# A change to a kernel

A Trainium2 kernel in raw Bass. Each change is traced through the code before it is run; then its result is given, and at the end why.

## The inputs

From the reference program:

~~~python
D_MODEL = 1024
BATCH = 1
SEQ = 512
DEPTH = 2
CHUNK = 64
N_MIXERS = 2
N_MLSTM = (DEPTH + 1) // 2
N_RGLRU = DEPTH // 2
ML_HEADS = 8
ML_QK_DIM = D_MODEL // 2 // ML_HEADS
ML_V_DIM = D_MODEL // ML_HEADS
ML_QK = ML_HEADS * ML_QK_DIM
ML_V = ML_HEADS * ML_V_DIM
ML_IN = 2 * ML_QK + 2 * ML_V + 2 * ML_HEADS
GATE_CAP = 15.0
ML_M_INIT = -1e30
LRU_WIDTH = D_MODEL
LRU_BLOCKS = 4
LRU_BLOCK = LRU_WIDTH // LRU_BLOCKS
CONV_WIDTH = 4
LRU_C = 8.0
_FF_RAW = -(-8 * D_MODEL // 3)
D_FF = -(-_FF_RAW // 256) * 256
EPS = 1e-6
kernel_name = "hybrid_mlstm_rglru_trunk"
~~~

The reference program's inputs, by name, type and shape:

~~~text
x: float32 [1, 512, 1024]
ml_w_in: float32 [1, 1024, 3088]
ml_b_if: float32 [1, 16]
ml_head_norm: float32 [1, 1024]
ml_w_out: float32 [1, 1024, 1024]
lru_w_in: float32 [1, 1024, 2048]
lru_conv_w: float32 [1, 4, 1024]
lru_conv_b: float32 [1, 1024]
lru_w_gate_a: float32 [1, 4, 256, 256]
lru_b_gate_a: float32 [1, 1024]
lru_w_gate_x: float32 [1, 4, 256, 256]
lru_b_gate_x: float32 [1, 1024]
lru_lambda: float32 [1, 1024]
lru_w_out: float32 [1, 1024, 1024]
norm_pre_mix: float32 [2, 1024]
norm_post_mix: float32 [2, 1024]
norm_pre_ffn: float32 [2, 1024]
norm_post_ffn: float32 [2, 1024]
ffn_w_gate: float32 [2, 1024, 2816]
ffn_w_up: float32 [2, 1024, 2816]
ffn_w_down: float32 [2, 2816, 1024]
~~~

## The kernel

This version passes the check below. Parts that the changes do not touch are left out, as marked.

~~~python
from contextlib import ExitStack
import numpy as np
import concourse.bass as bass
import concourse.mybir as mybir
F32 = mybir.dt.float32
F32R = mybir.dt.float32r
ALU = mybir.AluOpType
ACT = mybir.ActivationFunctionType
P = 128
D = 1024
S = 512
KT = D // P
TT = S // P
HALF = S // 2
HEADS = 8
DK = 64
DV = 128
QK = HEADS * DK
VW = HEADS * DV
GATE_CAP = 15.0
LRU_C = 8.0
CONV = 4
FF = 2816
FT = FF // P
EPS = 1e-6
NEG = -1e30
BC = 256
FP = FF // BC
DKT = FT // 2
N_Q, N_K, N_V, N_O = 0, 2, 4, 8
N_MLOUT = 12
N_UP0 = 16
N_DOWN0 = N_UP0 + 2 * FP
N_U = N_DOWN0 + 2 * KT
N_GB0 = N_U + 4
N_GA, N_GX = N_GB0 + 1, N_GB0 + 2
N_GB1 = N_GX + 1
N_RGOUT = N_GB1 + 3
N_UP1 = N_RGOUT + 4
N_DOWN1 = N_UP1 + 2 * FP
N_END = N_DOWN1 + 2 * KT
V_PREMIX, V_POSTMIX, V_PREFFN, V_POSTFFN, V_HEAD, V_CONVW, V_CONVB, V_LAM, V_BA = (
    0, 16, 32, 48, 64, 72, 104, 112, 120)
# ... lines 44 to 46 left out
RESULT_BANKS = [(0, 3), (4, 6), (1, 2), (0, 3)]
def build(nc, a, out):
    ctx = ExitStack()
    with ctx:
        free = [-(-nc.sbuf_base // 64) * 64]
        def sb(name, shape, dt=F32):
            size = int(np.prod(shape[1:])) * 4
            t = nc.alloc_sbuf_tensor_at(name, shape, dt, offset=free[0])
            free[0] += -(-size // 32) * 32
            return t
        vt = sb("vt", [P, P])
        vx = sb("vx", [P, KT])
        ident = sb("ident", [P, P])
        ones = sb("ones", [P, P])
        small = sb("small", [P, 32])
        expo = sb("expo", [P, 8])
        bif = sb("bif", [P, 2])
        h = sb("h", [P, KT, S])
        xs_at = free[0]
        xsh = sb("xsh", [P, KT, S], F32R)
        xsl = sb("xsl", [P, KT, S], F32R)
        y = sb("y", [P, KT, S])
        raw = [sb(f"raw{s}", [P, 2048]) for s in range(2)]
        wh = [sb(f"wh{s}", [P, 2048], F32R) for s in range(2)]
        wl = [sb(f"wl{s}", [P, 2048], F32R) for s in range(2)]
# ... lines 72 to 75 left out
        sil = sb("sil", [P, 2, S])
# ... lines 77 to 80 left out
        assert free[0] <= nc.sbuf_usable_end, (free[0], nc.sbuf_usable_end)
# ... lines 82 to 88 stand in the diff
        ct = sb("ct", [P, TT, HEADS])
        emt = sb("emt", [P, TT, HEADS])
        mask = sb("mask", [P, P])
# ... lines 92 to 101 stand in the diff
        xin = sb("xin", [P, TT, D])
        vrow = sb("vrow", [P, P])
        vrow2 = sb("vrow2", [KT, P])
# ... lines 105 to 113 stand in the diff
        at_uch = free[0]
# ... lines 115 to 117 left out
        sgi = sb("sgi", [P, 2, S])
        lamc = sb("lamc", [P, 6, KT])
        assert free[0] <= end, (free[0], end)
        free[0] = at_uch
        la = sb("la", [P, KT, S])
        lt = sb("lt", [P, KT, S])
        free[0] = xs_at
        outT = sb("outT", [P, TT, D])
        bank = [ctx.enter_context(nc.psum_tensor(f"bank{i}", [P, 512], F32))[:, :] for i in range(8)]
        M = bank[:4]
        SUM = bank[4:6]
        ROW = bank[6:8]
        def sem(name):
            return ctx.enter_context(nc.semaphore(name))
        x_in = [sem(f"x_in{j}") for j in range(TT)]
        vec_in = sem("vec_in")
        gw_in = sem("gw_in")
        stored = sem("stored")
        raw_in = [sem("raw_in0"), sem("raw_in1")]
        hi_done = sem("hi_done")
        lo_done = sem("lo_done")
        w_used = sem("w_used")
        consts = sem("consts")
        cz = sem("cz")
        vT_done = sem("vT_done")
        v_ready = sem("v_ready")
        xT_done = sem("xT_done")
        hx_v = sem("hx_v")
# ... lines 146 to 164 left out
        xh = sem("xh")
        xl_v = sem("xl_v")
        xl_p = sem("xl_p")
# ... lines 168 to 173 left out
        in_done = sem("in_done")
        in_v = sem("in_v")
        in_a = sem("in_a")
        gates_mm = sem("gates_mm")
        g_a = sem("g_a")
        g_v = sem("g_v")
        gT = sem("gT")
        gT_out = sem("gT_out")
        mrow = sem("mrow")
        msk = sem("msk")
        decs = sem("decs")
        score = sem("score")
        ptd = sem("ptd")
        pv = sem("pv")
        nsq = sem("nsq")
        dens = sem("dens")
        mroot = sem("mroot")
        nscd = sem("nscd")
# ... lines 192 to 198 stand in the diff
        conv = sem("conv")
        uh = sem("uh")
        ul = sem("ul")
        gb_done = sem("gb_done")
        gb_out = sem("gb_out")
        ga_done = sem("ga_done")
        ga_out = sem("ga_out")
# ... lines 206 to 209 left out
        roots = sem("roots")
# ... lines 211 to 217 stand in the diff
        oc_v = sem("oc_v")
        oc_a = sem("oc_a")
        block = ctx.enter_context(nc.Block())
        def kview(t, c=BC):
            n = KT if c == BC else DKT
            return t[:, 0:n * c].rearrange("p (k c) -> p k c", c=c)
        def rows(w):
            return w.rearrange("(k p) c -> p k c", p=P)
        w_in = rows(a["ml_w_in"][0])
# ... lines 227 to 240 left out
        def in_ready(i):
            if i < 2:
                return in_done, i + 1
            if i < 4:
                return w_used, i - 1
            b = (i - 4) // 2
            return (in_done, 3 + b) if i % 2 == 0 else (w_used, N_K + b + 1)
        def u_ready(i):
# ... lines 249 to 253 left out
            return (u_done, 3 + b) if i % 2 == 0 else (w_used, N_U + 3 + b)
# ... lines 255 to 261 stand in the diff
                return (gate_done, up_done)[b], FP * layer + 1 + j
            return w_used, nu + 2 * j + b + 1
# ... lines 264 to 267 left out
        def _(sp):
            def load(n, src, c=BC, slot=None, wait=None, landed=None):
                s = n % 2 if slot is None else slot
                if wait is None:
                    wait = n - 1 if n >= 2 else None
                if wait is not None:
                    sp.wait_ge(lo_done, wait)
                sp.dma_start(kview(raw[s], c), src).then_inc(raw_in[s], 16)
# ... lines 276 to 282 stand in the diff
            def ffn(layer, nu, nd):
                wg, wu = rows(a["ffn_w_gate"][layer]), rows(a["ffn_w_up"][layer])
                wd = rows(a["ffn_w_down"][layer])
                with sp.Fori(0, FP) as j:
                    load(0, wg[:, :, bass.ds(j * BC, BC)], slot=0, wait=nu + 2 * j - 1)
                    load(1, wu[:, :, bass.ds(j * BC, BC)], slot=1, wait=nu + 2 * j)
                with sp.Fori(0, KT) as m:
                    load(0, wd[:, 0:DKT, bass.ds(m * P, P)], c=P, slot=0, wait=nd + 2 * m - 1)
                    load(1, wd[:, DKT:FT, bass.ds(m * P, P)], c=P, slot=1, wait=nd + 2 * m)
# ... lines 292 to 309 left out
        def _(act):
            def hi(n, c=2048, slot=None, landed=None, used=None):
                s = n % 2 if slot is None else slot
                act.wait_ge(raw_in[s], 16 * (n // 2 + 1) if landed is None else landed)
                if used is None:
                    used = n - 1 if n >= 2 else None
                if used is not None:
                    act.wait_ge(w_used, used)
                act.activation(wh[s][:, 0:c], raw[s][:, 0:c], ACT.Copy).then_inc(hi_done, 1)
# ... lines 319 to 375 left out
            def boundary(bd, lst, n):
# ... lines 377 to 382 left out
                hi(n + 1)
# ... lines 384 to 407 stand in the diff
                               ACT.Square, accum_out=small[:, 16 + j:17 + j]).then_inc(xsum, 1)
# ... lines 409 to 423 left out
            act.activation(gl_[0:8, :], gy[0:8, :], ACT.Ln).then_inc(g_a, 1)
            act.wait_ge(g_a, 3)
            act.activation(gi[0:8, :], gl_[0:8, :], ACT.Exp, scale=-1.0).then_inc(g_a, 1)
# ... lines 427 to 451 stand in the diff
                if t >= 2:
                    act.wait_ge(dens, t - 1)
                for j in range(TT):
                    src = ROW[j // 2][:, (j % 2) * (DV + 1):(j % 2) * (DV + 1) + DV]
# ... lines 456 to 472 stand in the diff
            hi(15)
# ... lines 474 to 509 left out
            def gelu(g, b0):
                for m in range(2):
                    act.wait_ge(*gb_ready(g, m))
                    act.activation(gel[:, 2 * g + m, :], bank[b0 + m][:, :], ACT.Gelu_apprx_tanh).then_inc(gb_out, 1)
            gelu(0, 0)
# ... lines 515 to 528 stand in the diff
            act.wait_ge(ga_out, 2 * KT)
# ... lines 530 to 535 left out
            for g in range(1, 4):
                gelu(g, [None, 0, 2, 0][g])
                if g == 1:
# ... lines 539 to 548 stand in the diff
            hi(N_RGOUT + 3)
# ... lines 550 to 552 left out
            for j in range(TT):
                act.wait_ge(oT, 2 * j + 2)
# ... lines 555 to 565 stand in the diff
            def ysq(bd, q):
# ... lines 567 to 569 left out
            def residual(bd, q):
                for k in range(KT):
# ... lines 572 to 577 stand in the diff
                    t = slice(q * HALF, (q + 1) * HALF)
                    pool.tensor_tensor(xsl[:, k, t], y[:, k, t], xsh[:, k, t].bitcast(F32),
                                       ALU.subtract).then_inc(xl_p, 1)
            def boundary(bd):
# ... lines 582 to 585 left out
                xs_lo(bd + 1, 0)
# ... lines 587 to 599 stand in the diff
            pool.memset(ones[:, :], 1.0).then_inc(consts, 1)
            pool.memset(expo[:, :], -0.5).then_inc(consts, 1)
# ... lines 602 to 605 left out
            pool.affine_select(out=ident[:, :], in_=ident[:, :], compare_op=ALU.not_equal, fill=1.0, base=0,
                               pattern=[[-1, P]], channel_multiplier=1).then_inc(consts, 1)
            pool.affine_select(out=mask[:, :], in_=mask[:, :], compare_op=ALU.is_ge, fill=NEG, base=0,
# ... lines 609 to 666 stand in the diff
                dve.wait_ge(wait, at)
# ... lines 668 to 707 left out
            def boundary(bd, lst, n, g_post, g_pre):
# ... lines 709 to 725 left out
                scale_y(bd, 1, g_post)
# ... lines 727 to 733 stand in the diff
                    up = bank[2 * q + 1][:, :].rearrange("p (m t) -> p m t", m=2)
# ... lines 735 to 742 left out
                    dve.wait_ge(act_h, n)
# ... lines 744 to 751 stand in the diff
                        dve.wait_ge(silu, n)
# ... lines 753 to 756 left out
                        dve.wait_ge(prod_done, n)
# ... lines 758 to 799 stand in the diff
            dve.tensor_scalar(gy[0:G, :], ge[0:G, :], 1.0, None, ALU.add).then_inc(g_v, 1)
# ... lines 801 to 812 left out
            dve.tensor_tensor_scan(out=gm[0:G, :], data0=glf[0:G, :], data1=gli[0:G, :], initial=NEG,
                                   op0=ALU.add, op1=ALU.max).then_inc(g_v, 1)
# ... lines 815 to 823 stand in the diff
            for i in range(8, 16):
                dve.wait_ge(*in_ready(i))
                blk, b = (i - 8) // 2, (i - 8) % 2
                for j in range(2):
# ... lines 828 to 848 stand in the diff
                if t >= 2:
                    dve.wait_ge(nscd, t - 1)
                d = den[:, t % 2]
                for b in range(2):
                    src = ROW[b][:, 0:2 * (DV + 1)].rearrange("p (j c) -> p j c", j=2)[:, :, DV]
# ... lines 854 to 862 left out
            def normalise(t):
# ... lines 864 to 866 left out
                for j in range(TT):
                    src = ROW[j // 2][:, (j % 2) * (DV + 1):(j % 2) * (DV + 1) + DV]
                    last = dve.tensor_scalar(nsc[t % 2][:, j, :], src, den[:, t % 2, 3, j:j + 1], None, ALU.mult)
# ... lines 870 to 896 stand in the diff
# ... lines 897 to 900 left out
            def convolve(k, ready):
                dve.wait_ge(u_out, ready)
                for j in range(CONV - 1):
                    if j:
                        dve.wait_ge(conv, 3 * k + j)
                    w = V_CONVW + j * KT + k
# ... lines 907 to 913 stand in the diff
                                     op0=ALU.add, op1=ALU.subtract).then_inc(upz, 1)
# ... lines 915 to 921 left out
# ... lines 922 to 931 stand in the diff
# ... lines 932 to 934 left out
            for m in range(KT):
# ... lines 936 to 939 left out
                dve.tensor_tensor_scan(out=y[:, m, :], data0=la[:, m, :], data1=uc[:, m, :], initial=0.0,
                                       op0=ALU.mult, op1=ALU.add).then_inc(rsq, 1)
# ... lines 942 to 952 stand in the diff
            scale_y(3, 0, V_POSTFFN + KT)
# ... lines 954 to 963 left out
        def _(pe):
            def products(dst, sh, sl, mh, ml, first, last):
                pe.matmul(dst, sh, mh, start=first, stop=False)
                pe.matmul(dst, sh, ml, start=False, stop=False)
                return pe.matmul(dst, sl, mh, start=False, stop=last)
            def split_block(n, mm, dst, t0, nt, ready=None):
                s = n % 2
                for k in range(KT):
                    if ready is not None:
                        ready(k)
                    c = slice(mm * P, (mm + 1) * P)
                    last = products(dst, kview(wh[s])[:, k, c], kview(wl[s])[:, k, c],
                                    xsh[:, k, t0:t0 + nt], xsl[:, k, t0:t0 + nt], k == 0, k == KT - 1)
                return last
            def full_block(n, banks, done, waits=None, ready=None):
                pe.wait_ge(lo_done, n + 1)
                for mm in range(2):
                    if waits is not None:
                        waits(mm)
                    last = split_block(n, mm, banks[mm], 0, S, ready if mm == 0 else None)
                    last.then_inc(w_used if mm else done, 1)
# ... lines 985 to 1002 left out
            def row_h(p, q):
# ... lines 1004 to 1009 stand in the diff
# ... lines 1010 to 1038 left out
            def out_proj(bd, n, ready):
                base = items_before[bd]
                full_block(n, [M[0], M[1]], item_done, ready=ready)
                full_block(n + 1, [M[2], M[3]], item_done)
                for b in range(2):
                    pe.wait_ge(lo_done, n + 3 + b)
                    pe.wait_ge(item_out, base + b + 1)
                    for mm in range(2):
                        last = split_block(n + 2 + b, mm, M[b][:, mm * HALF:(mm + 1) * HALF], 0, HALF)
                    last.then_inc(item_done, 1)
                for b in range(2):
                    pe.wait_ge(item_out, base + b + 3)
                    for mm in range(2):
                        last = split_block(n + 2 + b, mm, M[2 + b][:, mm * HALF:(mm + 1) * HALF], HALF, HALF)
                        if b == 0 and mm == 0:
                            sum_y_a(bd)
                    last.then_inc(w_used, 1)
                    if b == 0:
                        row_y(bd, 0)
                sum_h(bd, 0)
                sum_y_b(bd)
                row_h(bd + 1, 0)
# ... lines 1061 to 1067 left out
            def ffn(layer, nu, nd):
# ... lines 1069 to 1111 left out
                if layer == 0:
# ... lines 1113 to 1134 stand in the diff
                last = pe.matmul(SUM[0][0:40, :], gw[:, k, :], y[:, k, :], start=(k == 0), stop=(k == KT - 1))
            last.then_inc(gates_mm, 1)
            for b in range(2):
                full_block(N_K + b, [M[2 * b], M[2 * b + 1]], in_done,
                           waits=lambda mm, b=b: pe.wait_ge(in_v, 2 * b + mm + 1))
# ... lines 1140 to 1146 left out
            for b in range(4):
                n = N_V + b
                pe.wait_ge(lo_done, n + 1)
                for bb in range(2):
                    i = 8 + 2 * b + bb
                    pe.wait_ge(in_v, i - 3)
                    for j in range(2):
                        for k in range(KT):
                            t = slice((2 * bb + j) * P, (2 * bb + j + 1) * P)
                            last = products(M[i % 4][:, j * 256:(j + 1) * 256], xsh[:, k, t], xsl[:, k, t],
# ... lines 1157 to 1177 stand in the diff
                pe.wait_ge(ptd, t + 1)
# ... lines 1179 to 1186 left out
            def turn(t):
                pe.wait_ge(nscd, t + 1)
                if t:
                    pe.wait_ge(ym, t)
# ... lines 1191 to 1221 stand in the diff
                def bank_read(mm, b=b):
                    if b == 1:
                        pe.wait_ge(ga_out, 16)
# ... lines 1225 to 1233 stand in the diff
                if q == 1:
# ... lines 1235 to 1266 left out
~~~

## The check

Each version is built for the chip and then run in the instruction-level simulator with its race detector on. The run must end, and the outputs must be finite and agree with the reference within bounds. A version can fail by a data race, a semaphore race, a deadlock, NaN or inf, wrong values, a read of memory that it has not written, or a refusal by the build. The simulator fills memory that was never written with NaN and refuses most reads of bytes that still belong to an earlier tile.

## Change 1, to the kernel above

~~~diff
--- before.py
+++ after.py
@@ -82,7 +82,7 @@
         end = free[0]
         free[0] = region
         qT = sb("qT", [P, QK // P, S])
-        kT = sb("kT", [P, QK // P, S])
+        kT = sb("kT", [P, HEADS, S])
         v = sb("v", [P, TT, HEADS, DV + 1])
         sigo = sb("sigo", [P, KT, S])
         z = sb("z", [HEADS, S])
@@ -92,10 +92,9 @@
         sel = sb("sel", [HEADS, HEADS, P])
         early = free[0]
         masked = [sb(f"masked{i}", [P, TT, P]) for i in range(2)]
-        dec = [sb(f"dec{i}", [P, 1280]) for i in range(2)]
+        dec = sb("dec", [P, 1280])
         pt = [sb(f"pt{i}", [P, 1280]) for i in range(2)]
         nsc = [sb(f"nsc{i}", [P, TT, DV]) for i in range(2)]
-        ymix = [sb(f"ymix{i}", [P, S]) for i in range(2)]
         den = sb("den", [P, 2, 4, TT])
         assert free[0] <= end, (free[0], end)
         free[0] = early
@@ -105,9 +104,10 @@
         gw = sb("gw", [P, KT, 40])
         assert free[0] <= end
         free[0] = early
-        tg, ge, gy, gl_, gd, gi, gli, glf, gB, gm, gc, gem, gz = (
-            sb(f"g{i}", [40, S]) for i in range(13))
-        assert free[0] <= end + 0
+        ge, gy, gl_, gd, gi, gli, glf, gB, gm, gc, gem, gz = (
+            sb(f"g{i}", [40, S]) for i in range(12))
+        tg = sil[0:40, 0, :]
+        assert free[0] <= end
         free[0] = region
         upad = sb("upad", [P, KT, CONV - 1 + S + 1])
         uc = sb("uc", [P, KT, S])
@@ -192,7 +192,9 @@
         nT = sem("nT")
         ym = sem("ym")
         ymh = sem("ymh")
-        yml = sem("yml")
+        yml_v = sem("yml_v")
+        yml_p = sem("yml_p")
+        kz = sem("kz")
         u_done = sem("u_done")
         u_out = sem("u_out")
         upz = sem("upz")
@@ -211,7 +213,8 @@
         den_step = sem("den_step")
         ry = sem("ry")
         ryh = sem("ryh")
-        ryl = sem("ryl")
+        ryl_v = sem("ryl_v")
+        ryl_p = sem("ryl_p")
         lam_a = sem("lam_a")
         lam_v = sem("lam_v")
         oT = sem("oT")
@@ -255,7 +258,7 @@
         def gb_ready(g, m):
             return (gb_done, g + 1) if m == 0 else (w_used, N_GB0 + 1 if g == 0 else N_GB1 + g)
         def ga_ready(m, g):
-            return (ga_done, 2 * m + g + 1) if m < KT - 1 else (w_used, N_GA + g + 1)
+            return (ga_done, (KT - 1) * g + m + 1) if m < KT - 1 else (w_used, N_GA + g + 1)
         def gate_ready(layer, b, j, m):
             nu = (N_UP0, N_UP1)[layer]
             if m == 0:
@@ -276,7 +279,27 @@
             x = a["x"][0].rearrange("(j p) d -> p j d", p=P)
             for j in range(TT):
                 sp.dma_start(xin[:, j, :], x[:, j, :]).then_inc(x_in[j], 16)
-            for n in range(12):
+            load(0, w_in[:, :, 0:BC])
+            def vec(ap, row, n):
+                sp.dma_start(vrow[row:row + n, :], ap).then_inc(vec_in, 16)
+            vec(a["norm_pre_mix"].rearrange("l (k p) -> (l k) p", p=P), V_PREMIX, 16)
+            vec(a["norm_post_mix"].rearrange("l (k p) -> (l k) p", p=P), V_POSTMIX, 16)
+            vec(a["norm_pre_ffn"].rearrange("l (k p) -> (l k) p", p=P), V_PREFFN, 16)
+            vec(a["norm_post_ffn"].rearrange("l (k p) -> (l k) p", p=P), V_POSTFFN, 16)
+            vec(a["ml_head_norm"].rearrange("l (k p) -> (l k) p", p=P), V_HEAD, 8)
+            vec(a["lru_conv_w"].rearrange("l j (k p) -> (l j k) p", p=P), V_CONVW, 32)
+            vec(a["lru_conv_b"].rearrange("l (k p) -> (l k) p", p=P), V_CONVB, 8)
+            vec(a["lru_lambda"].rearrange("l (k p) -> (l k) p", p=P), V_LAM, 8)
+            vec(a["lru_b_gate_a"].rearrange("l (k p) -> (l k) p", p=P), V_BA, 8)
+            sp.dma_start(vrow2[:, :], a["lru_b_gate_x"].rearrange("l (k p) -> (l k) p", p=P)).then_inc(vec_in, 16)
+            load(1, w_in[:, :, BC:2 * BC])
+            sp.wait_ge(cz, 2)
+            gcol = 2 * QK + 2 * VW
+            sp.dma_start(gw[:, :, 0:8], w_in[:, :, gcol:gcol + 8]).then_inc(gw_in, 16)
+            sp.dma_start(gw[:, :, 32:40], w_in[:, :, gcol + 8:gcol + 16]).then_inc(gw_in, 16)
+            sp.dma_start(bif[0:8, 0:1], a["ml_b_if"][0, 0:8].rearrange("(p o) -> p o", o=1)).then_inc(gw_in, 16)
+            sp.dma_start(bif[32:40, 0:1], a["ml_b_if"][0, 8:16].rearrange("(p o) -> p o", o=1)).then_inc(gw_in, 16)
+            for n in range(2, 12):
                 load(n, w_in[:, :, n * BC:(n + 1) * BC])
             for n in range(4):
                 load(N_MLOUT + n, w_mlout[:, :, n * BC:(n + 1) * BC])
@@ -384,24 +407,6 @@
                 xs_hi(bd + 1, 0)
                 squares_h(bd, 1)
                 xs_hi(bd + 1, 1)
-            def vec(ap, row, n):
-                act.dma_start(vrow[row:row + n, :], ap).then_inc(vec_in, 16)
-            vec(a["norm_pre_mix"].rearrange("l (k p) -> (l k) p", p=P), V_PREMIX, 16)
-            vec(a["norm_post_mix"].rearrange("l (k p) -> (l k) p", p=P), V_POSTMIX, 16)
-            vec(a["norm_pre_ffn"].rearrange("l (k p) -> (l k) p", p=P), V_PREFFN, 16)
-            vec(a["norm_post_ffn"].rearrange("l (k p) -> (l k) p", p=P), V_POSTFFN, 16)
-            vec(a["ml_head_norm"].rearrange("l (k p) -> (l k) p", p=P), V_HEAD, 8)
-            vec(a["lru_conv_w"].rearrange("l j (k p) -> (l j k) p", p=P), V_CONVW, 32)
-            vec(a["lru_conv_b"].rearrange("l (k p) -> (l k) p", p=P), V_CONVB, 8)
-            vec(a["lru_lambda"].rearrange("l (k p) -> (l k) p", p=P), V_LAM, 8)
-            vec(a["lru_b_gate_a"].rearrange("l (k p) -> (l k) p", p=P), V_BA, 8)
-            act.dma_start(vrow2[:, :], a["lru_b_gate_x"].rearrange("l (k p) -> (l k) p", p=P)).then_inc(vec_in, 16)
-            act.wait_ge(cz, 2)
-            gcol = 2 * QK + 2 * VW
-            act.dma_start(gw[:, :, 0:8], w_in[:, :, gcol:gcol + 8]).then_inc(gw_in, 16)
-            act.dma_start(gw[:, :, 32:40], w_in[:, :, gcol + 8:gcol + 16]).then_inc(gw_in, 16)
-            act.dma_start(bif[0:8, 0:1], a["ml_b_if"][0, 0:8].rearrange("(p o) -> p o", o=1)).then_inc(gw_in, 16)
-            act.dma_start(bif[32:40, 0:1], a["ml_b_if"][0, 8:16].rearrange("(p o) -> p o", o=1)).then_inc(gw_in, 16)
             for j in range(TT):
                 act.wait_ge(x_in[j], 16)
                 act.activation(y[:, 2 * j:2 * j + 2, :], xin[:, j, :].rearrange("p (a t) -> p a t", a=2),
@@ -427,25 +432,19 @@
             hi(4)
             act.wait_ge(g_v, 5)
             act.activation(gem[0:8, :], gm[0:8, :], ACT.Exp, scale=-2.0).then_inc(g_a, 1)
-            for n in range(5, 12):
+            for n in range(5, 10):
                 hi(n)
-            for i in range(8):
-                if i == 2:
-                    hi(12)
-                act.wait_ge(*in_ready(16 + i))
-                act.activation(sigo[:, i, :], bank[i % 4][:, :], ACT.Sigmoid).then_inc(in_a, 1)
-            hi(13)
             OFF = [0, 512, 1024, 896]
             def decays(t):
                 act.wait_ge(msk, t + 1)
-                if t >= 2:
-                    act.wait_ge(ptd, t - 1)
+                if t:
+                    act.wait_ge(ptd, t)
                 for i in range(TT):
-                    act.activation(dec[t % 2][:, OFF[i]:OFF[i] + P], masked[t % 2][:, i, :], ACT.Exp,
+                    act.activation(dec[:, OFF[i]:OFF[i] + P], masked[t % 2][:, i, :], ACT.Exp,
                                    bias=ct[:, i, t:t + 1])
                 for i in range(TT - 1):
-                    last = act.activation(dec[t % 2][:, OFF[i] + P:OFF[i] + S - P * i],
-                                          SUM[t % 2][:, (i + 1) * P:S], ACT.Exp, bias=ct[:, i, t:t + 1])
+                    last = act.activation(dec[:, OFF[i] + P:OFF[i] + S - P * i],
+                                          SUM[0][:, (i + 1) * P:S], ACT.Exp, bias=ct[:, i, t:t + 1])
                 last.then_inc(decs, 1)
             def square_nums(t):
                 act.wait_ge(pv, t + 1)
@@ -456,17 +455,25 @@
                     last = act.activation(hsq[:, j, 0:DV], src, ACT.Square, scale=float(DV) ** -0.5,
                                           accum_out=den[:, t % 2, 0, j:j + 1])
                 last.then_inc(nsq, 1)
+            def out_gate(t):
+                act.wait_ge(*in_ready(16 + t))
+                act.activation(sigo[:, t, :], SUM[1], ACT.Sigmoid).then_inc(in_a, 1)
             def mix_hi(t):
                 act.wait_ge(ym, t + 1)
-                act.activation(xsh[:, t, :], ymix[t % 2][:, :], ACT.Copy).then_inc(ymh, 1)
+                act.activation(xsh[:, t, :], y[:, t, :], ACT.Copy).then_inc(ymh, 1)
             act.wait_ge(gT_out, 1)
-            for t in range(HEADS + 2):
-                if t < HEADS:
-                    decays(t)
-                if 1 <= t <= HEADS:
+            for t in range(HEADS):
+                decays(t)
+                if t >= 1:
                     square_nums(t - 1)
-                if t >= 2:
-                    mix_hi(t - 2)
+                if t in (2, 4, 6):
+                    hi(9 + t // 2)
+                out_gate(t)
+            square_nums(HEADS - 1)
+            for t in range(HEADS):
+                mix_hi(t)
+                if t == HEADS - 3:
+                    hi(13)
             items(0, [0, 1], ITEMS_OUT)
             hi(14)
             items(0, [2, 3], ITEMS_OUT)
@@ -515,14 +522,15 @@
             hi(N_GX)
             for m in range(KT):
                 act.wait_ge(*ga_ready(m, 0))
-                act.activation(y[:, m, :], bank[2 + 2 * (m % 2)][:, :], ACT.Sigmoid,
+                act.activation(y[:, m, :], bank[2 + m % 2][:, :], ACT.Sigmoid,
                                bias=vt[:, V_BA + m:V_BA + m + 1]).then_inc(ga_out, 1)
+            hi(N_GB1)
+            for m in range(KT):
                 act.wait_ge(*ga_ready(m, 1))
                 if m >= 2:
                     act.wait_ge(iu, m - 1)
-                act.activation(sgi[:, m % 2, :], bank[3 + 2 * (m % 2)][:, :], ACT.Sigmoid,
+                act.activation(sgi[:, m % 2, :], bank[2 + m % 2][:, :], ACT.Sigmoid,
                                bias=vx[:, m:m + 1]).then_inc(ga_out, 1)
-            hi(N_GB1)
             hi(N_GB1 + 1)
             act.wait_ge(lam_v, 3)
             act.wait_ge(w_used, N_GX + 1)
@@ -539,10 +547,10 @@
                     hi(N_GB1 + 2)
                 if g == 2:
                     hi(N_RGOUT)
-            hi(N_RGOUT + 1)
             for m in range(KT):
                 act.wait_ge(ry, m + 1)
                 act.activation(xsh[:, m, :], lt[:, m, :], ACT.Copy).then_inc(ryh, 1)
+            hi(N_RGOUT + 1)
             items(2, [0, 1], ITEMS_OUT)
             hi(N_RGOUT + 2)
             items(2, [2, 3], ITEMS_OUT)
@@ -555,11 +563,6 @@
                 act.activation(outT[:, j, 512:1024], bank[RESULT_BANKS[j][1]][:, :], ACT.Copy).then_inc(oc_a, 1)
         @block.gpsimd
         def _(pool):
-            def lo(n, c=2048, slot=None, count=None):
-                s = n % 2 if slot is None else slot
-                pool.wait_ge(hi_done, n + 1 if count is None else count)
-                pool.tensor_tensor(wl[s][:, 0:c], raw[s][:, 0:c], wh[s][:, 0:c].bitcast(F32),
-                                   ALU.subtract).then_inc(lo_done, 1)
             def root(dst, src, n, mean, mean_at, done):
                 pool.wait_ge(mean, mean_at)
                 pool.tensor_tensor(dst, src, expo[:, 0:n], ALU.pow).then_inc(done, 1)
@@ -572,6 +575,11 @@
                     pool.wait_ge(yscaled, 16 * bd + 8 * q + k + 1)
                     t = slice(q * HALF, (q + 1) * HALF)
                     pool.tensor_tensor(h[:, k, t], h[:, k, t], y[:, k, t], ALU.add).then_inc(h_up, 1)
+            def mix_lo(hi_at, src, done):
+                for k in range(1, KT, 2):
+                    pool.wait_ge(hi_at, k + 1)
+                    pool.tensor_tensor(xsl[:, k, :], src[:, k, :], xsh[:, k, :].bitcast(F32),
+                                       ALU.subtract).then_inc(done, 1)
             def xs_lo(p, q):
                 for k in range(1, KT, 2):
                     pool.wait_ge(xh, 16 * p + 8 * q + k + 1)
@@ -587,13 +595,6 @@
                 residual(bd, 1)
                 hsqr(bd + 1, 1)
                 xs_lo(bd + 1, 1)
-            def ffn(nu, nd):
-                with pool.Fori(1, FP) as j:
-                    lo(0, slot=0, count=nu + 2 * j + 1)
-                    lo(1, slot=1, count=nu + 2 * j + 2)
-                with pool.Fori(0, KT) as m:
-                    lo(0, DKT * P, slot=0, count=nd + 2 * m + 1)
-                    lo(1, DKT * P, slot=1, count=nd + 2 * m + 2)
             pool.memset(gw[:, :, :], 0.0).then_inc(cz, 1)
             pool.memset(bif[:, :], 0.0).then_inc(cz, 1)
             pool.memset(ident[:, :], 0.0).then_inc(consts, 1)
@@ -609,58 +610,46 @@
                                pattern=[[1, P]], channel_multiplier=-1).then_inc(consts, 1)
             pool.affine_select(out=sel[:, :, :], in_=sel[:, :, :], compare_op=ALU.not_equal, fill=1.0, base=0,
                                pattern=[[-1, HEADS], [0, P]], channel_multiplier=1).then_inc(consts, 1)
-            lo(0)
             hsqr(0, 0)
             hsqr(0, 1)
             xs_lo(0, 0)
-            lo(1)
             xs_lo(0, 1)
-            for n in range(2, 14):
-                lo(n)
-            for t in range(HEADS + 2):
-                if 1 <= t <= HEADS:
-                    pool.wait_ge(dens, t)
-                    pool.tensor_tensor(den[:, (t - 1) % 2, 3, :], den[:, (t - 1) % 2, 2, :], expo[:, 0:TT],
-                                       ALU.pow).then_inc(mroot, 1)
-                if t >= 2:
-                    pool.wait_ge(ymh, t - 1)
-                    pool.tensor_tensor(xsl[:, t - 2, :], ymix[t % 2][:, :], xsh[:, t - 2, :].bitcast(F32),
-                                       ALU.subtract).then_inc(yml, 1)
-            lo(14)
-            lo(15)
+            pool.wait_ge(xl_p, 8)
+            for e in range(2):
+                if e:
+                    pool.wait_ge(kz, 1)
+                o = DK * (1 - e)
+                pool.memset(kT[o:o + DK, e:HEADS:2, :], 0.0).then_inc(kz, 1)
+            pool.wait_ge(kz, 2)
+            for t in range(HEADS):
+                pool.wait_ge(dens, t + 1)
+                pool.tensor_tensor(den[:, t % 2, 3, :], den[:, t % 2, 2, :], expo[:, 0:TT],
+                                   ALU.pow).then_inc(mroot, 1)
+            mix_lo(ymh, y, yml_p)
             boundary(0)
-            ffn(N_UP0, N_DOWN0)
             boundary(1)
-            lo(N_U + 2)
-            lo(N_U + 3)
             def u_lo(k):
                 pool.wait_ge(uh, k + 1)
                 pool.tensor_tensor(ucl[:, k, :], uc[:, k, :], uch[:, k, :].bitcast(F32), ALU.subtract).then_inc(ul, 1)
-            for k in range(4):
+            for k in range(KT):
                 u_lo(k)
-            lo(N_GB0)
-            lo(N_GA)
-            for k in range(4, 8):
-                u_lo(k)
-            for n in range(N_GX, N_RGOUT + 2):
-                lo(n)
-            for m in range(KT):
-                pool.wait_ge(ryh, m + 1)
-                pool.tensor_tensor(xsl[:, m, :], lt[:, m, :], xsh[:, m, :].bitcast(F32), ALU.subtract).then_inc(ryl, 1)
-            lo(N_RGOUT + 2)
-            lo(N_RGOUT + 3)
+            mix_lo(ryh, lt, ryl_p)
             boundary(2)
-            ffn(N_UP1, N_DOWN1)
             ysq(3, 0)
             residual(3, 0)
             ysq(3, 1)
             residual(3, 1)
         @block.vector
         def _(dve):
-            def lo(n):
-                s = n % 2
-                dve.wait_ge(hi_done, n + 1)
-                dve.tensor_tensor(wl[s][:, :], raw[s][:, :], wh[s][:, :].bitcast(F32), ALU.subtract).then_inc(lo_done, 1)
+            def lo(n, c=2048, slot=None, count=None):
+                s = n % 2 if slot is None else slot
+                dve.wait_ge(hi_done, n + 1 if count is None else count)
+                dve.tensor_tensor(wl[s][:, 0:c], raw[s][:, 0:c], wh[s][:, 0:c].bitcast(F32),
+                                  ALU.subtract).then_inc(lo_done, 1)
+            def mix_lo(k, hi_at, src, done):
+                dve.wait_ge(hi_at, k + 1)
+                dve.tensor_tensor(xsl[:, k, :], src[:, k, :], xsh[:, k, :].bitcast(F32),
+                                  ALU.subtract).then_inc(done, 1)
             def mean(dst, src, done):
                 dve.tensor_scalar(dst, src, 1.0 / D, EPS, ALU.mult, ALU.add).then_inc(done, 1)
             def to_diag(col, wait, at, done, free, free_at):
@@ -727,7 +716,7 @@
                 hmeans(bd, 1)
                 to_diag(14, hroot, 2 * bd + 4, hdiag, yrow, 2 * bd + 2)
                 xs_build(bd + 1, 1, g_pre)
-            def ffn(layer):
+            def ffn(layer, nu, nd):
                 base = 22 * layer
                 def half(q):
                     t = slice(q * HALF, (q + 1) * HALF)
@@ -744,8 +733,11 @@
                     dve.tensor_tensor(actl[:, 0:2, t], prod[:, :, 0:HALF], acth[:, 0:2, t].bitcast(F32),
                                       ALU.subtract).then_inc(act_l, 1)
                 half(0)
+                lo(nu + 2)
                 half(1)
+                lo(nu + 3)
                 with dve.Fori(1, FP) as j:
+                    lo(0, slot=0, count=nu + 3 + 2 * j)
                     for m in range(2):
                         n = base + 2 * j + m + 1
                         dve.wait_ge(*gate_ready(layer, 1, j, m))
@@ -758,42 +750,51 @@
                         dve.tensor_copy(dst_h, prod[:, m, :]).then_inc(act_h, 1)
                         dve.wait_ge(act_h, n)
                         dve.tensor_tensor(dst_l, prod[:, m, :], dst_h.bitcast(F32), ALU.subtract).then_inc(act_l, 1)
+                    lo(0, slot=1, count=nu + 4 + 2 * j)
                 bd = 2 * layer + 1
                 clear_acc(bd)
+                c = DKT * P
                 with dve.Fori(0, 6) as m:
+                    lo(0, c, slot=0, count=nd + 3 + 2 * m)
+                    lo(0, c, slot=1, count=nd + 4 + 2 * m)
                     dve.wait_ge(item_out, items_before[bd] + 1 + m)
                     dve.wait_ge(item_acc, accs_before[bd] + 1 + m)
                     dve.tensor_tensor(accy[:, :], accy[:, :], sqy[:, :], ALU.add).then_inc(item_acc, 1)
+                lo(nd + 14, c)
+                lo(nd + 15, c)
                 accumulate(bd, 6, ITEMS_DOWN)
-            dve.wait_ge(vT_done, 1)
-            dve.tensor_copy(vt[:, :], ROW[0][:, 0:P])
-            dve.tensor_copy(vx[:, :], ROW[0][:, P:P + KT]).then_inc(v_ready, 1)
-            dve.wait_ge(v_ready, 1)
-            for k in range(0, 6, 2):
+            for k in range(0, KT, 2):
                 dve.wait_ge(xT_done, k + 1)
                 dve.tensor_copy(h[:, k, :], bank[k][:, :]).then_inc(hx_v, 1)
-            dve.wait_ge(xT_done, 7)
-            dve.tensor_copy(h[:, 6, :], bank[6][:, :]).then_inc(hx_v, 1)
             for q in range(2):
                 dve.wait_ge(xsum, 2 * q + 2)
                 mean(small[:, 8 + 2 * q:10 + 2 * q], small[:, 16 + 2 * q:18 + 2 * q], hmean)
-            dve.wait_ge(gw_in, 64)
-            dve.tensor_scalar(bif[0:40, 1:2], bif[0:40, 0:1], 1.0 / GATE_CAP, None, ALU.mult).then_inc(g_v, 1)
+            dve.wait_ge(vT_done, 1)
+            dve.tensor_copy(vt[:, :], bank[0][:, 0:P])
+            dve.tensor_copy(vx[:, :], bank[0][:, P:P + KT]).then_inc(v_ready, 1)
+            dve.wait_ge(v_ready, 1)
+            lo(0)
             dve.wait_ge(consts, 9)
             dve.wait_ge(hx_a, 4)
             dve.wait_ge(hx_v, 4)
             to_diag(12, hroot, 1, hdiag, None, 0)
             xs_build(0, 0, V_PREMIX)
+            lo(1)
             to_diag(14, hroot, 2, hdiag, hrow, 1)
             xs_build(0, 1, V_PREMIX)
+            dve.wait_ge(gw_in, 64)
+            dve.tensor_scalar(bif[0:40, 1:2], bif[0:40, 0:1], 1.0 / GATE_CAP, None, ALU.mult).then_inc(g_v, 1)
             def q_out(i):
                 dve.wait_ge(*in_ready(i))
                 q, m0 = i // 2, 2 * (i % 2)
                 dve.tensor_scalar(qT[:, m0:m0 + 2, q * HALF:(q + 1) * HALF],
                                   bank[i][:, :].rearrange("p (m t) -> p m t", m=2), float(DK) ** -0.5, None,
                                   ALU.mult).then_inc(in_v, 1)
-            for i in range(4):
+            for i in range(3):
                 q_out(i)
+            lo(2)
+            q_out(3)
+            lo(3)
             G = HEADS
             dve.wait_ge(g_a, 2)
             dve.tensor_scalar(gli[0:G, :], tg[0:G, :], GATE_CAP, None, ALU.mult)
@@ -815,9 +816,15 @@
             dve.wait_ge(g_v, 5)
             dve.tensor_tensor(z[:, :], gB[0:G, :], gm[0:G, :], ALU.subtract)
             dve.tensor_tensor(gc[0:G, :], gli[0:G, :], gB[0:G, :], ALU.subtract).then_inc(g_v, 1)
+            dve.wait_ge(kz, 2)
             for i in range(4, 8):
                 dve.wait_ge(*in_ready(i))
-                dve.tensor_copy(kT[:, i - 4, :], bank[i - 4][:, :]).then_inc(in_v, 1)
+                for e in range(2):
+                    p = slice(DK * e, DK * (e + 1))
+                    last = dve.tensor_copy(kT[p, 2 * (i - 4) + e, :], bank[i - 4][p, :])
+                last.then_inc(in_v, 1)
+                if i % 2:
+                    lo(4 + (i - 5) // 2)
             dve.wait_ge(gT, 3)
             dve.tensor_copy(ct[:, :, :], SUM[1][:, 0:32].rearrange("p (j h) -> p j h", j=TT))
             dve.tensor_copy(emt[:, :, :], SUM[1][:, 32:64].rearrange("p (j h) -> p j h", j=TT)).then_inc(gT_out, 1)
@@ -828,21 +835,23 @@
                     last = dve.tensor_copy(v[:, 2 * b + j, 2 * blk:2 * blk + 2, 0:DV],
                                            bank[i % 4][:, j * 256:(j + 1) * 256].rearrange("p (h d) -> p h d", h=2))
                 last.then_inc(in_v, 1)
+                if b:
+                    lo(6 + blk)
             OFF = [0, 512, 1024, 896]
             def add_mask(t):
                 dve.wait_ge(mrow, t + 1)
                 if t >= 2:
                     dve.wait_ge(decs, t - 1)
-                dve.tensor_tensor(masked[t % 2][:, :, :], SUM[t % 2][:, :].rearrange("p (j l) -> p j l", j=TT),
+                dve.tensor_tensor(masked[t % 2][:, :, :], SUM[0][:, :].rearrange("p (j l) -> p j l", j=TT),
                                   mask[:, None, :].to_broadcast([P, TT, P]), ALU.add).then_inc(msk, 1)
             def weigh(t):
                 dve.wait_ge(decs, t + 1)
                 dve.wait_ge(score, t + 1)
                 if t >= 2:
                     dve.wait_ge(pv, t - 1)
-                dve.tensor_tensor(pt[t % 2][:, 0:512], dec[t % 2][:, 0:512], M[0][:, :], ALU.mult)
-                dve.tensor_tensor(pt[t % 2][:, 512:1024], dec[t % 2][:, 512:1024], M[1][:, :], ALU.mult)
-                dve.tensor_tensor(pt[t % 2][:, 1024:1280], dec[t % 2][:, 1024:1280], M[2][:, 0:256],
+                dve.tensor_tensor(pt[t % 2][:, 0:512], dec[:, 0:512], M[0][:, :], ALU.mult)
+                dve.tensor_tensor(pt[t % 2][:, 512:1024], dec[:, 512:1024], M[1][:, :], ALU.mult)
+                dve.tensor_tensor(pt[t % 2][:, 1024:1280], dec[:, 1024:1280], M[2][:, 0:256],
                                   ALU.mult).then_inc(ptd, 1)
             def denominators(t):
                 dve.wait_ge(nsq, t + 1)
@@ -870,27 +879,31 @@
                 last.then_inc(nscd, 1)
             def gate_out(t):
                 dve.wait_ge(nT, t + 1)
-                if t == 0:
-                    dve.wait_ge(in_a, 8)
-                if t >= 2:
-                    dve.wait_ge(yml, t - 1)
-                dve.scalar_tensor_tensor(out=ymix[t % 2][:, :], in0=M[3][:, :], scalar=vt[:, V_HEAD + t:V_HEAD + t + 1],
+                dve.wait_ge(in_a, t + 1)
+                dve.scalar_tensor_tensor(out=y[:, t, :], in0=M[3][:, :], scalar=vt[:, V_HEAD + t:V_HEAD + t + 1],
                                          in1=sigo[:, t, :], op0=ALU.mult, op1=ALU.mult).then_inc(ym, 1)
             for t in range(HEADS + 2):
                 if t < HEADS:
                     add_mask(t)
+                    weigh(t)
                 if 1 <= t <= HEADS:
                     denominators(t - 1)
                     normalise(t - 1)
-                if t < HEADS:
-                    weigh(t)
+                if t in (2, 4, 6):
+                    lo(9 + t // 2)
                 if t >= 2:
                     gate_out(t - 2)
+            for k in (0, 2, 4):
+                mix_lo(k, ymh, y, yml_v)
+            mix_lo(6, ymh, y, yml_v)
+            lo(13)
             clear_acc(0)
             for i in range(4):
+                if i % 2:
+                    lo(14 + i // 2)
                 accumulate(0, i, ITEMS_OUT)
             boundary(0, ITEMS_OUT, N_UP0, V_POSTMIX, V_PREFFN)
-            ffn(0)
+            ffn(0, N_UP0, N_DOWN0)
             boundary(1, ITEMS_DOWN, N_U, V_POSTFFN, V_PREMIX + KT)
             dve.scalar_tensor_tensor(out=lamc[:, 0, :], in0=vt[:, V_LAM:V_LAM + KT], scalar=-1.0,
                                      in1=vt[:, V_LAM:V_LAM + KT], op0=ALU.mult, op1=ALU.max).then_inc(lam_v, 1)
@@ -907,7 +920,14 @@
                     dve.scalar_tensor_tensor(out=uc[:, k, :], in0=upad[:, k, j:j + S], scalar=vt[:, w:w + 1],
                                              in1=uc[:, k, :], op0=ALU.mult, op1=ALU.add).then_inc(conv, 1)
             for k in range(KT):
+                if k == 1:
+                    lo(N_U + 2)
+                if k == 3:
+                    lo(N_U + 3)
+                if k == 6:
+                    lo(N_GB0)
                 convolve(k, 3 if k < 2 else 4 if k < 4 else k + 1)
+            lo(N_GA)
             dve.wait_ge(lam_a, 2)
             dve.reciprocal(lamc[:, 4, :], lamc[:, 2, :])
             dve.scalar_tensor_tensor(out=lamc[:, 5, :], in0=lamc[:, 2, :], scalar=-1.0, in1=lamc[:, 1, :],
@@ -922,10 +942,14 @@
             dve.wait_ge(upz, 5)
             dve.tensor_scalar(lamc[:, 4, :], lamc[:, 2, :], LRU_C, None, ALU.mult)
             dve.tensor_scalar(lamc[:, 5, :], lamc[:, 2, :], -LRU_C, None, ALU.mult).then_inc(lam_v, 1)
+            lo(N_GX)
             for m in range(KT):
-                dve.wait_ge(ga_out, 2 * m + 2)
+                if m == 2:
+                    lo(N_GB1)
+                dve.wait_ge(ga_out, KT + m + 1)
                 dve.wait_ge(ul, m + 1)
                 dve.tensor_tensor(uc[:, m, :], uc[:, m, :], sgi[:, m % 2, :], ALU.mult).then_inc(iu, 1)
+            lo(N_GB1 + 1)
             for m in range(KT):
                 dve.wait_ge(ab, m + 1)
                 dve.tensor_tensor(y[:, m, :], la[:, m, :], la[:, m, :], ALU.mult).then_inc(rsq, 1)
@@ -942,11 +966,20 @@
                 dve.wait_ge(rsq, KT + 2 * m + 2)
                 dve.wait_ge(gb_out, m + 1)
                 dve.tensor_tensor(lt[:, m, :], y[:, m, :], gel[:, m, :], ALU.mult).then_inc(ry, 1)
+                if m == 3:
+                    lo(N_GB1 + 2)
+                if m == 5:
+                    lo(N_RGOUT)
+            for k in range(0, KT, 2):
+                mix_lo(k, ryh, lt, ryl_v)
+            lo(N_RGOUT + 1)
             clear_acc(2)
             for i in range(4):
+                if i % 2:
+                    lo(N_RGOUT + 2 + i // 2)
                 accumulate(2, i, ITEMS_OUT)
             boundary(2, ITEMS_OUT, N_UP1, V_POSTMIX + KT, V_PREFFN + KT)
-            ffn(1)
+            ffn(1, N_UP1, N_DOWN1)
             accumulate(3, 7, ITEMS_DOWN)
             ymeans(3, 0)
             to_diag(4, yroot, 7, ydiag, hrow, 8)
@@ -1004,6 +1037,8 @@
                 pe.wait_ge(hdiag, 2 * p + q + 1)
                 pe.matmul(ROW[q][:, HALF:S], ones[:, :], diag[:, :, :].rearrange("p a t -> p (a t)"),
                           start=True, stop=True).then_inc(hrow, 1)
+            def mix_ready(even, odd):
+                return lambda k: pe.wait_ge(odd if k % 2 else even, k // 2 + 1)
             def xs_ready(p, q):
                 def ready(k):
                     if k % 2 == 0:
@@ -1113,22 +1148,22 @@
                     sum_h(bd, 0)
                     sum_y_b(bd)
                     row_h(bd + 1, 0)
+            pe.wait_ge(consts, 9)
+            for j in range(TT):
+                pe.wait_ge(x_in[j], 16)
+                for k in range(KT):
+                    last = pe.transpose(bank[k][:, j * P:(j + 1) * P], xin[:, j, k * P:(k + 1) * P], ident[:, :])
+                    if j == TT - 1:
+                        last.then_inc(xT_done, 1)
             pe.wait_ge(vec_in, 160)
-            pe.wait_ge(consts, 9)
-            pe.transpose(ROW[0][:, 0:P], vrow[:, :], ident[:, :])
-            pe.transpose(ROW[0][:, P:P + KT], vrow2[:, :], ident[0:KT, 0:KT]).then_inc(vT_done, 1)
-            for k in range(KT):
-                if k == 6:
-                    pe.wait_ge(v_ready, 1)
-                for j in range(TT):
-                    if k == 0:
-                        pe.wait_ge(x_in[j], 16)
-                    last = pe.transpose(bank[k][:, j * P:(j + 1) * P], xin[:, j, k * P:(k + 1) * P], ident[:, :])
-                last.then_inc(xT_done, 1)
+            pe.wait_ge(hx_v, 1)
+            pe.transpose(bank[0][:, 0:P], vrow[:, :], ident[:, :])
+            pe.transpose(bank[0][:, P:P + KT], vrow2[:, :], ident[0:KT, 0:KT]).then_inc(vT_done, 1)
             pe.wait_ge(hx_v, 4)
             row_h(0, 0)
             pe.wait_ge(hx_a, 4)
             row_h(0, 1)
+            pe.wait_ge(v_ready, 1)
             first_two(N_Q, 0, in_done)
             pe.wait_ge(gw_in, 64)
             for k in range(KT):
@@ -1157,21 +1192,16 @@
                                             kview(wh[n % 2])[:, k, :], kview(wl[n % 2])[:, k, :],
                                             k == 0, k == KT - 1)
                     last.then_inc(w_used if bb else in_done, 1)
-            for b in range(4):
-                full_block(N_O + b, [M[2 * (b % 2)], M[2 * (b % 2) + 1]], in_done,
-                           waits=lambda mm, b=b: (pe.wait_ge(in_v, 13 + 2 * b + mm) if b < 2
-                                                  else pe.wait_ge(in_a, 2 * b + mm - 3)))
             OFF = [0, 512, 1024, 896]
             def scores(t):
-                if t >= 2:
-                    pe.wait_ge(decs, t - 1)
-                pe.matmul(SUM[t % 2][:, :], sel[:, t, :], z[:, :], start=True, stop=True).then_inc(mrow, 1)
+                if t:
+                    pe.wait_ge(decs, t)
+                pe.matmul(SUM[0][:, :], sel[:, t, :], z[:, :], start=True, stop=True).then_inc(mrow, 1)
                 if t:
                     pe.wait_ge(ptd, t)
-                hp = slice(DK * (t % 2), DK * (t % 2) + DK)
                 for i in (0, 1, 2, 3):
                     dst = [M[0][:, :], M[1][:, 0:384], M[2][:, 0:256], M[1][:, 384:512]][i]
-                    last = pe.matmul(dst, kT[hp, t // 2, i * P:(i + 1) * P], qT[hp, t // 2, i * P:S],
+                    last = pe.matmul(dst, kT[:, t, i * P:(i + 1) * P], qT[:, t // 2, i * P:S],
                                      start=True, stop=True)
                 last.then_inc(score, 1)
             def outputs(t):
@@ -1191,31 +1221,41 @@
                 for j in range(TT):
                     last = pe.transpose(M[3][:, j * P:(j + 1) * P], nsc[t % 2][:, j, :], ident[:, :])
                 last.then_inc(nT, 1)
-            pe.wait_ge(in_a, 8)
+            def out_gate(t):
+                if t % 2 == 0:
+                    pe.wait_ge(lo_done, N_O + t // 2 + 1)
+                if t:
+                    pe.wait_ge(in_a, t)
+                split_block(N_O + t // 2, t % 2, SUM[1], 0, S).then_inc(w_used if t % 2 else in_done, 1)
+            pe.wait_ge(gT_out, 1)
+            pe.wait_ge(in_v, 16)
             for t in range(HEADS + 2):
                 if t < HEADS:
                     scores(t)
                 if 1 <= t <= HEADS:
                     outputs(t - 1)
+                if t < HEADS:
+                    out_gate(t)
                 if t >= 2:
                     turn(t - 2)
-            out_proj(0, N_MLOUT, lambda k: pe.wait_ge(yml, k + 1))
+            out_proj(0, N_MLOUT, mix_ready(yml_v, yml_p))
             ffn(0, N_UP0, N_DOWN0)
             first_two(N_U, 2, u_done, 1)
             for b in range(2):
                 full_block(N_U + 2 + b, [M[2 * b], M[2 * b + 1]], u_done,
                            waits=lambda mm, b=b: pe.wait_ge(u_out, 2 * b + mm + 1))
             full_block(N_GB0, [M[0], M[1]], gb_done, waits=lambda mm: pe.wait_ge(u_out, 5 + mm))
-            pe.wait_ge(lo_done, N_GX + 1)
             pe.wait_ge(u_out, 8)
-            for m in range(KT):
-                pe.wait_ge(ul, 2 * (m // 2) + 2)
-                for g, n in ((0, N_GA), (1, N_GX)):
-                    if m >= 2:
-                        pe.wait_ge(ga_out, 2 * (m - 2) + g + 1)
+            for g, n in ((0, N_GA), (1, N_GX)):
+                pe.wait_ge(lo_done, n + 1)
+                for m in range(KT):
+                    if g == 0:
+                        pe.wait_ge(ul, 2 * (m // 2) + 2)
+                    if g or m >= 2:
+                        pe.wait_ge(ga_out, KT * g + m - 1)
                     for k in range(2):
                         kk, c = 2 * (m // 2) + k, slice((m % 2) * P, (m % 2 + 1) * P)
-                        last = products(bank[2 + g + 2 * (m % 2)][:, :], kview(wh[n % 2])[:, kk, c],
+                        last = products(bank[2 + m % 2], kview(wh[n % 2])[:, kk, c],
                                         kview(wl[n % 2])[:, kk, c], uch[:, kk, :], ucl[:, kk, :], k == 0, k == 1)
                     last.then_inc(w_used if m == KT - 1 else ga_done, 1)
             for b in range(3):
@@ -1225,9 +1265,8 @@
                     else:
                         pe.wait_ge(gb_out, (1 if b == 0 else 3) + mm)
                 full_block(N_GB1 + b, [M[0], M[1]] if b != 1 else [M[2], M[3]], gb_done, waits=bank_read)
-            out_ready = lambda k: pe.wait_ge(ryl, k + 1)
             pe.wait_ge(gb_out, 8)
-            out_proj(2, N_RGOUT, out_ready)
+            out_proj(2, N_RGOUT, mix_ready(ryl_v, ryl_p))
             ffn(1, N_UP1, N_DOWN1)
             sum_y_b(3)
             for q in range(2):
~~~

### Trace

1. Hunks in order.
   - `kT` grows to `[P, HEADS, S]`. `dec` becomes single and `ymix` goes. `tg` moves onto `sil[0:40, 0, :]`, leaving twelve g tiles.
   - Semaphores `yml` and `ryl` split into `_v` and `_p`. `kz` is new.
   - `ga_ready` counts seven per gate.
   - SP takes over the `vec` and `gw` DMAs from ACT.
   - ACT interleaves `hi(10..12)` and `out_gate` with the heads. `mix_hi` reads `y`.
   - The GA and GX loops separate and use banks 2 and 3.
   - Pool loses every `lo`, and gains the `kT` memsets and an odd-k `mix_lo`.
   - DVE takes every `lo`, even-k `mix_lo`, half-partition `kT` copies and `weigh` directly after `add_mask`.
   - PE transposes x with j outside, puts `vrow` into bank 0, uses K=128 scores, SUM[0] for mask rows and SUM[1] for output gates.

2. Space from `region`. Fixed part: qT 8192, kT 16384, v 16512, sigo 16384, z 2048, ct and emt 256, mask 512, sel 4096, together 64384. It was 56192. Old tail: masked 4096, dec 10240, pt 10240, nsc 4096, ymix 4096, den 128 = 32896, ending at 89088. New tail 23680 ends at 88064. The g tail is 12*2048 = 24576 and ends at 88960. The xin tail is 18688. All stay below 89088, which already fitted.

3. Does `tg` in `sil` overlap live data? The definitions around `sil` and `region` are left out, as is any earlier scratch use of `sil`. The printed uses, `gli` from `tg` and the later FFN, are far apart in the dependency chain. No printed line makes a conflict.

4. Startup. Transposes fill bank k at column j*128 and signal at j=3. DVE drains banks 0, 2, 4, 6; the `hx_a` side drains the odd ones. The vector transposes wait `hx_v` 1, so bank 0 has been read. `row_h(0, 0)` waits `hx_v` 4 for bank 6, and `row_h(0, 1)` waits `hx_a` 4 for bank 7. `first_two` waits `v_ready` before reusing bank 0. Ten vector DMAs give 160 and four `gw_in` give 64. Each wait is for the full total, which the Trainium skill's DMA page requires for landed data. `gw` still follows `cz` 2.

5. Can `lo(0)` or `lo(1)` on DVE block? Old pool ran `lo(0)` before `hsqr`, so ACT's `hi(0)` had to precede work needing `hroot`. That closes `lo(0)`. For `lo(1)` and `lo(3)` the ACT lines holding `hi(1..3)` are left out, so their order is not decided here.

6. Projection phase. `lo(2)` follows `q_out(2)`, which waits `w_used` 1. `lo(3)` follows `q_out(3)`, `w_used` 2. At i=5 `lo(4)` follows `w_used` 3, and at i=7 `lo(5)` follows `w_used` 4. ACT reaches `hi(5)` after `g_v` 5, which DVE gave before the kT loop. At i=9, 11, 13, 15 come `lo(6..9)`, after `w_used` 5 to 8. PE's V block 4 needs `lo_done` 5, available from i=5. No cycle.

7. kT contents. The memset with e=0 clears rows 64-127 of even heads, and e=1 clears rows 0-63 of odd heads. DVE writes rows 64e to 64e+63 of head 2(i-4)+e. So all rows are written, and the K=128 product adds zeros for the other head of `qT[:, t // 2]`. DVE waits `kz` 2 and PE waits `in_v` 16 (4+4+8). The memsets cannot be outrun by the copies.

8. Head loop, single `dec`. `decays(t)` waits `ptd` t, so `weigh(t-1)` has read it. `scores(t)` waits `decs` t, and ACT had waited `msk` t first, so both SUM[0] readers are done. `masked[t%2]` is guarded by `decs` t-1.

9. Output gates. PE at t uses block 8+t//2 and SUM[1], waiting `in_a` t; t=0 is covered by `gT_out` 1. `in_ready(16)` is `in_done` 9, against 2+2+4 earlier plus one. `in_ready(17)` is `w_used` 9, block 8. `in_ready(23)` is `w_used` 12. These agree.

10. Does the interleaving lock? At t=2 `hi(10)` needs `w_used` 9 from PE t=1. DVE's `lo(10)` follows `normalise(1)`, which needs `nsq` 2, issued by ACT before `hi(10)`. PE at t=4 needs `lo_done` 11, given by DVE t=2. At t=4 `hi(11)` needs block 9, finished at PE t=3. At t=6 `hi(12)` needs block 10, finished at t=5; PE t=6 needs `lo_done` 12 from DVE t=4. `turn(t-2)` needs `nscd` t-1 from DVE iteration t-1, and `gate_out(t-2)` comes after that turn in the same iteration. The last trips t=8, 9 only drain.

11. `y` as the mixed output. Could `gate_out` overwrite `y` while pool or PE reads the old x? The gate matmul precedes `g_a` 2, and pool issues `kz` only after `xl_p` 8 (4+4), which DVE waits for. `mix_hi(0)` overwrites `xsh` after ACT waited `w_used` 12, so all O products have finished. Could `items` overwrite `y` while pool's `mix_lo` reads? Output needs the PE block, whose `mix_ready` waits both semaphores for all eight k. Closed.

12. `hi(13)` at mix index 5 needs `w_used` 12. DVE's `mix_lo(6)` waits `ymh` 7, then `lo(13)`. At i=1 and i=3 DVE runs `lo(14)` and `lo(15)`; ACT reaches these after items 0,1 and 2,3, and accumulates 0 and 2 are already issued.

13. FFN. Counts: nu+2 and nu+3 first; j=1 gives blocks nu+4 and nu+5; j=10 gives nu+22 and nu+23, the first two down blocks. Those run at width 2048, where columns past 1408 hold old, written weights. Down m=0 gives nd+2, nd+3; m=5 gives nd+12, nd+13; then nd+14, nd+15. Bases 38 and 90 are even, so slots match. ACT's loop bodies are left out.

14. RG-LRU. `lo` at k=1, 3, 6 depends on ACT order that is left out. `ga_done` reaches 7 then 14; m=7 uses `w_used` 60 and 61. PE waits `ga_out` 8g+m-1, exactly the reader of the same bank two steps back. `hi(N_GX)` needs 59, `hi(N_GB1)` 60, `hi(N_GB1 + 1)` 61. `sgi` reuse waits `iu` m-1, and DVE's `ga_out` 9+m matches. `lo(63)` at m=3 follows `gb_out` 4, and ACT's `hi(63)` follows `gelu(1)`. `lo(64)` at m=5 follows `gelu(2)`; `gelu(3)` needs block 63, already ready. After `ryh`, `hi(65)` needs `w_used` 64, already reached.

15. New operands: pool memsets and subtracts touch SBUF only, which fits the Trainium skill's rule that GpSimd cannot access PSUM. The `kT` copies keep source and destination on the same partitions.

16. No printed line gives a fault. The riskiest new access is `gate_out` writing `y` and `mix_hi` overwriting `xsh`, closed by `kz` 2 and `w_used` 12. The remaining risk is a deadlock between DVE's in-line `lo` calls and unprinted ACT order. The forecast is that the version passes.

Verdict before the run: it passes the check (chance of passing: 82 in 100).

### Result

The version passed the check.

## Why change 1 passed

A near version failed with a data race:

~~~text
RaceCondition: Serialization hazard (Pool instruction with Q7 core 4 writing SBUF partitions 64-79 then Pool instruction with Q7 core 0 writing SBUF partitions 64-79): the earlier instruction is Pool instruction #26 and engine Pool is only synchronized with Pool instructions through #18 when the current instruction issues; two Q7 cores both reading, or both writing, the same 16 SBUF partitions at the same time can corrupt data and hang the Pool engine (seen on trn2 hardware). Make the Pool engine wait for the earlier instruction's completion before it issues the current one.
Earlier instruction:
[cut]
~~~

From that version to this one:

~~~diff
--- before.py
+++ after.py
@@ -615,8 +615,11 @@
             xs_lo(0, 0)
             xs_lo(0, 1)
-            for t in range(HEADS):
-                o = DK * (1 - t % 2)
-                last = pool.memset(kT[o:o + DK, t, :], 0.0)
-            last.then_inc(kz, 1)
+            pool.wait_ge(xl_p, 8)
+            for e in range(2):
+                if e:
+                    pool.wait_ge(kz, 1)
+                o = DK * (1 - e)
+                pool.memset(kT[o:o + DK, e:HEADS:2, :], 0.0).then_inc(kz, 1)
+            pool.wait_ge(kz, 2)
             for t in range(HEADS):
                 pool.wait_ge(dens, t + 1)
@@ -814,5 +817,5 @@
             dve.tensor_tensor(z[:, :], gB[0:G, :], gm[0:G, :], ALU.subtract)
             dve.tensor_tensor(gc[0:G, :], gli[0:G, :], gB[0:G, :], ALU.subtract).then_inc(g_v, 1)
-            dve.wait_ge(kz, 1)
+            dve.wait_ge(kz, 2)
             for i in range(4, 8):
                 dve.wait_ge(*in_ready(i))
~~~

The place most likely to break is the new clearing of `kT` on Pool. The deciding rule is from the message, and the settled mapping agrees: Q7 cores count from the operand's start partition, and two cores must not write the same 16 partitions at once. The subtracts of `xs_lo(0, 1)` start at partition 0, so core 4 writes partitions 64-79. `pool.memset(kT[o:o + DK, e:HEADS:2, :], 0.0)` with `e` = 0 has `o` = 64, so there core 0 writes 64-79. The bytes differ, but the partitions are shared.

`pool.wait_ge(xl_p, 8)` keeps it right: each `xs_lo(0, q)` adds four, so 8 means that every subtract has completed.

The near version went from `xs_lo(0, 1)` straight to `last = pool.memset(kT[o:o + DK, t, :], 0.0)`, with `o` = 64 at `t` = 0. Its message has core 4 and then core 0 on 64-79, with the earlier instruction #26 and Pool synchronized only through #18. That pair is likely the last `xs_lo` subtract and the first memset. Later, `pool.wait_ge(kz, 2)` orders the memsets before the full-partition `pow`. The two memsets cover disjoint halves, so the `kz` 1 wait between them does not guard a shared partition.

The trace in hindsight. The forecast was right, but the trace never tested the hazard shown by the near version. Step 7 checked that the `kT` rows are filled, and step 15 checked only that Pool's operands lie in SBUF. Step 11 counted `xl_p` 8 as 4+4 correctly, but used it to protect `y`, not to separate Q7 cores.

Step 16 is false in "The riskiest new access is `gate_out` writing `y`": it is the memset starting at partition 64, closed by `pool.wait_ge(xl_p, 8)`. The recounted space totals, semaphore values and block numbers hold.

Steps 3, 5, 13 and 14 left points to unprinted lines: other uses of `sil` and the order of ACT's `hi` calls. The pass settles these for the simulator; the chip was not run.

To carry over. When a change adds a Pool instruction whose operand starts at a partition other than 0, map its Q7 cores from that start, and check that a Pool wait or an explicit drain separates it from any other Pool instruction in which a different core also reads, or also writes, the same 16 partitions, even in another buffer.
